# A change to a kernel

A Trainium2 kernel in Tile for eight cores. Each change is traced through the code before it is run; then its result is given, and at the end why.

## The inputs

From the reference program:

~~~python
D_MODEL = 2048
BATCH = 1
SEQ = 256
DEPTH = 1
MIX_WIDTH = D_MODEL
RWKV_HEAD_DIM = 64
RWKV_WIDTH = MIX_WIDTH // 2
RWKV_HEADS = RWKV_WIDTH // RWKV_HEAD_DIM
DECAY_LORA = 64
AAA_LORA = 64
GATE_LORA = 160
DIFF_HEAD_DIM = 64
DIFF_V_DIM = 2 * DIFF_HEAD_DIM
DIFF_WIDTH = MIX_WIDTH // 2
DIFF_HEADS = DIFF_WIDTH // DIFF_V_DIM
DIFF_QK_WIDTH = 2 * DIFF_HEADS * DIFF_HEAD_DIM
Q_BLOCK = 128
ROPE_THETA = 10000.0
D_FF = ((8 * D_MODEL // 3 + 255) // 256) * 256
N_BRANCHES = 2
NORM_EPS = 1e-6
RWKV_GN_EPS = 64e-5
SUBLN_EPS = 1e-5
RWKV_SEG_SIZES = (RWKV_WIDTH, RWKV_WIDTH, RWKV_WIDTH, DECAY_LORA, DECAY_LORA, AAA_LORA, AAA_LORA, GATE_LORA)
RWKV_COLS = sum(RWKV_SEG_SIZES)
DIFF_COLS = 2 * DIFF_QK_WIDTH + DIFF_WIDTH
GATE_COLS = N_BRANCHES * D_MODEL
IN_COLS = RWKV_COLS + DIFF_COLS + GATE_COLS
kernel_name = 'hybrid_rwkv7_diffattn_macaron_encoder'
~~~

The reference program's inputs, by name, type and shape, before any split over the cores:

~~~text
x: bfloat16 [1, 256, 2048]
ffn1_pre_g: bfloat16 [1, 2048]
ffn1_w_gu: bfloat16 [1, 2048, 11264]
ffn1_w_down: bfloat16 [1, 5632, 2048]
ffn1_post_g: bfloat16 [1, 2048]
mix_pre_g: bfloat16 [1, 2048]
w_in: bfloat16 [1, 2048, 10656]
mu_prev: bfloat16 [1, 3488]
mu_next: bfloat16 [1, 3488]
w0: bfloat16 [1, 2, 1024]
w_up: bfloat16 [1, 2, 64, 1024]
a0: bfloat16 [1, 2, 1024]
a_up: bfloat16 [1, 2, 64, 1024]
g_up: bfloat16 [1, 160, 1024]
k_k: bfloat16 [1, 1024]
k_a: bfloat16 [1, 1024]
r_k: bfloat16 [1, 16, 64]
gn_w: bfloat16 [1, 1024]
gn_b: bfloat16 [1, 1024]
lambda_q1: bfloat16 [1, 64]
lambda_k1: bfloat16 [1, 64]
lambda_q2: bfloat16 [1, 64]
lambda_k2: bfloat16 [1, 64]
subln_g: bfloat16 [1, 128]
w_branch_a: bfloat16 [1, 1024, 2048]
w_branch_b: bfloat16 [1, 1024, 2048]
w_out: bfloat16 [1, 2048, 2048]
mix_post_g: bfloat16 [1, 2048]
ffn2_pre_g: bfloat16 [1, 2048]
ffn2_w_gu: bfloat16 [1, 2048, 11264]
ffn2_w_down: bfloat16 [1, 5632, 2048]
ffn2_post_g: bfloat16 [1, 2048]
~~~

## The kernel

This version passes the check below. Parts that the changes do not touch are left out, as marked.

~~~python
import math
import numpy as np
import ml_dtypes
import concourse.bass as bass
import concourse.tile as tile
from concourse import mybir
from concourse.expressions import smin
BF = mybir.dt.bfloat16
F32 = mybir.dt.float32
A = mybir.AluOpType
AF = mybir.ActivationFunctionType
G8 = [list(range(8))]
DFF = 5632
FC = 704
RW = 3488
TH = math.exp(-0.5)
def input_shard_spec():
    c8 = ("core_a", "core_b", "hbm")
    return {
        "ffn1_w_down": (None, c8, None),
        "ffn2_w_down": (None, c8, None),
        "w_out": (None, c8, None),
# ... lines 23 to 34 left out
    }
def _bf(a):
    return np.ascontiguousarray(a.astype(ml_dtypes.bfloat16))
def _consts():
    p = np.arange(128)
    ident = np.eye(128)
# ... lines 41 to 51 left out
    half = 32
# ... lines 53 to 61 left out
        same = hs[:, None] == ht[None, :]
# ... lines 63 to 67 left out
    for d in range(2):
        q = np.arange(128)
        ht, t = q // 64, q % 64
        same = hs[:, None] == ht[None, :]
        for l in range(6):
            b = 1 << l
            blk = (s[:, None] // (2 * b)) == (t[None, :] // (2 * b))
            so, to = (s[:, None] // b) % 2, (t[None, :] // b) % 2
            m = same & blk & ((so == 0) & (to == 1) if d == 0 else (so == 1) & (to == 0))
            lev.append(m.astype(np.float64))
    lev = np.concatenate(lev, 1)
    late = _bf(np.concatenate([hblk, cen, perm, cos, sin, smask, lev], 1))
    return early, late
K = 1024
SPAN = {
    "early": (544, 0, 14), "rowsA": (256, 0, 0), "rowsP": (256, 0, 0), "gp": (64, 0, 0), "gv": (384, 0, 14), "onesf": (512, 0, 0), "onesr": (512, 0, 4),
    "xt0": (4 * K, 0, 0), "xt1": (4 * K, 0, 0), "xo": (4 * K, 0, 1), "xg": (8 * K, 0, 0), "junk": (4 * K, 0, 0),
    "R1": (K, 0, 1), "hres0": (K, 0, 14), "hres1": (K, 0, 14), "hm1": (3 * K, 0, 12), "lnr": (K, 0, 0),
    "wgu1": (44 * K, 0, 1), "wdn1": (20 * K, 0, 1),
    "wl": (2 * K, 0, 3), "wkk": (4 * K, 0, 3), "wr": (4 * K, 0, 3), "wv": (4 * K, 0, 3),
    "wq2": (4 * K, 0, 4), "wk2": (4 * K, 0, 4), "wv2": (4 * K, 0, 4), "wga": (8 * K, 0, 8), "wgb": (8 * K, 0, 8),
    "wba": (4 * K, 0, 8), "wbb": (4 * K, 0, 8), "wo": (8 * K, 0, 9),
    "late": (6400, 0, 8), "rowsB": (256, 0, 3), "bv": (128, 0, 8), "wup": (512, 0, 4), "aup": (512, 0, 4),
    "gup": (K, 0, 8), "lamt": (512, 0, 3), "nlam": (32, 3, 8),
    "send0": (4 * K, 1, 2), "send1": (4 * K, 1, 2), "recv0": (4 * K, 2, 2), "recv1": (4 * K, 2, 2),
    "uall0": (4 * K, 2, 8), "uall1": (4 * K, 2, 8),
    "lsh": (K, 3, 3), "lmine": (512, 3, 3), "lo": (4 * K, 3, 8), "kS": (K, 3, 4), "rS": (K, 3, 7), "vS": (K, 3, 7),
    "alz": (2 * K, 0, 5), "bez": (2 * K, 0, 5), "kaz": (2 * K, 0, 5), "vz": (K, 0, 5),
    "ksq": (512, 3, 4), "kn": (K, 3, 4), "kkn": (K, 3, 4), "the": (2 * K, 3, 4), "thw": (K, 3, 4),
    "sg": (2 * K, 4, 4), "aa": (2 * K, 4, 4), "cs": (2 * K, 4, 4), "cm": (2 * K, 4, 4), "cx": (2 * K, 4, 4),
    "ea": (2 * K, 4, 4), "eb": (2 * K, 4, 4), "er": (2 * K, 4, 4), "kd": (2 * K, 4, 7), "bb": (2 * K, 4, 4),
    "dm": (32, 4, 7), "rho": (K, 4, 7), "bs": (K, 4, 7), "bsb": (512, 4, 7), "bon": (K, 4, 8),
    "alT": (2 * K, 5, 7), "beT": (2 * K, 5, 7), "kaT": (2 * K, 5, 7), "vT": (K, 5, 7), "sc": (6 * K, 5, 7),
    "NL1": (2 * K, 5, 6), "NL2": (2 * K, 5, 6), "NL3": (2 * K, 5, 6), "NL4": (2 * K, 5, 6), "NL5": (2 * K, 5, 6),
    "Pm0": (2 * K, 5, 7), "Pm1": (2 * K, 5, 7), "Tm0": (2 * K, 5, 7), "Tm1": (2 * K, 5, 7),
    "RA": (2 * K, 5, 7), "Uz": (2 * K, 7, 7), "Wz": (2 * K, 7, 7), "Qz": (K, 7, 7), "Ph": (K, 7, 7), "St": (1536, 7, 7),
    "sgg": (4 * K, 4, 8), "sgb": (2 * K, 4, 8), "gg": (K, 4, 8), "ob": (512, 7, 8), "osq": (512, 7, 8), "yt": (K, 7, 8),
    "ya": (512, 7, 8), "yaall": (4 * K, 8, 8), "yball": (4 * K, 4, 8),
    "rawq": (512, 3, 8), "rawk": (512, 3, 8), "rtq": (K, 3, 8), "rtk": (K, 3, 8), "ruq": (K, 3, 8), "ruk": (K, 3, 8),
    "ropeq": (512, 3, 8), "ropek": (512, 3, 8), "v2": (512, 3, 8), "v2T": (512, 3, 8), "amT": (K, 3, 8),
    "ysq": (512, 3, 8), "yb": (512, 3, 8), "gta": (2 * K, 3, 8), "gtb": (2 * K, 3, 8), "mT": (K, 8, 9),
    "wgu2": (44 * K, 6, 11), "wdn2": (20 * K, 8, 12),
    "sendm0": (4 * K, 9, 10), "sendm1": (4 * K, 9, 10), "recvm0": (4 * K, 10, 10), "recvm1": (4 * K, 10, 10),
    "uallm0": (4 * K, 10, 11), "uallm1": (4 * K, 10, 11),
    "wd5": (4 * K, 0, 12),
    "sendf0": (4 * K, 12, 13), "sendf1": (4 * K, 12, 13), "recvf0": (4 * K, 13, 13), "recvf1": (4 * K, 13, 13),
    "fa0": (4 * K, 13, 14), "fa1": (4 * K, 13, 14),
}
def _place(order):
    placed, off = [], {}
    for n in order:
        b, s, e = SPAN[n]
        b = (b + 31) // 32 * 32
        o = 0
        moved = True
        while moved:
            moved = False
            for po, pb, ps, pe in placed:
                if ps <= e and s <= pe and po < o + b and o < po + pb:
                    o = po + pb
                    moved = True
        placed.append((o, b, s, e))
        off[n] = o
    return off, max(p[0] + p[1] for p in placed)
def _pack():
    rng = np.random.default_rng(0)
    names = sorted(SPAN, key=lambda n: (-SPAN[n][0], SPAN[n][1]))
    best = _place(names)
    rank = {n: i for i, n in enumerate(names)}
    for _ in range(60):
        r2 = {n: rank[n] + rng.normal() * 8 for n in names}
        cand = _place(sorted(names, key=lambda n: r2[n]))
        if cand[1] < best[1]:
            best, rank = cand, r2
    return best
def kernel(tc, ins, outs):
    nc = tc.nc
    V, S, T, GP, SY = nc.vector, nc.scalar, nc.tensor, nc.gpsimd, nc.sync
# ... lines 146 to 149 left out
    pid = SY.partition_id()
    offs, _ = _pack()
    with tc.sbuf_pool(name="per", bufs=1) as per, tc.sbuf_pool(name="wk", bufs=2) as wk, tc.psum_pool(
        name="ps", bufs=8
    ) as pp:
        def bank(dtype=F32):
            n = 512 if dtype == F32 else 1024
            return pp.tile([128, n], dtype, name="bk", tag="bk")
        def tl(shape, dtype, name, at=None):
            return per.tile(shape, dtype, name=name, offset=offs[at or name])
        def wt(shape, dtype, tag, bufs=None):
            kw = {} if bufs is None else {"bufs": bufs}
            return wk.tile(shape, dtype, name=tag, tag=tag, **kw)
        S.preload_act_table_set("natural_log_exp_and_others")
        chain = []
        def wload(o, i):
            ins_ = SY.dma_start(out=o, in_=i)
            if len(chain) >= 4:
                tc.add_manual_dep(
                    ins_.ins,
                    chain[-4].ins.name,
                    mybir.DependencyInfo(mybir.DependencyClass.Sync, mybir.DependencyReason.DATA),
                    reason="load pacing",
                )
            chain.append(ins_)
            return ins_
# ... lines 176 to 180 left out
        S.dma_start(out=early[:], in_=early_d[:])
# ... lines 182 to 184 left out
        S.dma_start(out=rowsP[:], in_=ins["ffn1_pre_g"][0].rearrange("(c p) -> c p", p=128))
        GP.memset(rowsA[0:16, :], 0.0)
        for i, n in enumerate(["", "ffn1_post_g", "mix_pre_g", "mix_post_g", "ffn2_pre_g", "ffn2_post_g"]):
# ... lines 188 to 191 left out
            )
        def load_gu(nm, tname, after=None):
            w = ins[nm][0]
            wt_ = tl([128, 16, 1408], BF, tname)
# ... lines 196 to 215 left out
        GP.memset(wd5[64:128, :], 0.0)
        def load_dn(nm, tname, after=None):
            w = ins[nm][0]
            wd = tl([128, 5, 2048], BF, tname)
            for k in range(5):
                i_ = wload(wd[:, k, :], w[k * 128 : (k + 1) * 128, :])
                if after is not None and k == 0:
                    hold(i_, after)
            wload(wd5[0:64, :], w[640:704, :])
            return [wd[:, k, :] for k in range(5)] + [wd5[:]]
        def hold(i_, after):
            tc.add_manual_dep(
                i_.ins,
                after.ins.name,
                mybir.DependencyInfo(mybir.DependencyClass.Sync, mybir.DependencyReason.DATA),
                reason="load held back",
            )
        wgu1 = load_gu("ffn1_w_gu", "wgu1")
        wdn1 = load_dn("ffn1_w_down", "wdn1")
        xo = tl([32, 2048], BF, "xo")
        for h in range(2):
            wload(xo[h * 16 : (h + 1) * 16, :], x2[bass.ds(pid * 16 + h * 128, 16), :])
        win = ins["w_in"][0]
        def wcols(tag, start, n):
            w_ = tl([128, 16, n], BF, tag)
            for k in range(0, 16, 8):
                wload(
                    w_[:, k : k + 8, :],
                    win[k * 128 : (k + 8) * 128, bass.ds(start, n)].rearrange("(k p) c -> p k c", p=128),
                )
            return w_
        lstart = smin(pid * 64, pid * 32 + 128)
        wl = wcols("wl", lstart + 3072, 64)
        wkk = wcols("wkk", pid * 128 + 1024, 128)
        wr = wcols("wr", pid * 128, 128)
        wv = wcols("wv", pid * 128 + 2048, 128)
        wq2 = wcols("wq2", pid * 128 + RW, 128)
        wk2 = wcols("wk2", pid * 128 + RW + 1024, 128)
        wv2 = wcols("wv2", pid * 128 + RW + 2048, 128)
        wga = wcols("wga", pid * 256 + RW + 3072, 256)
        wgb = wcols("wgb", pid * 256 + RW + 3072 + 2048, 256)
        wba = tl([128, 8, 256], BF, "wba")
        wbb = tl([128, 8, 256], BF, "wbb")
        wload(wbb[:], ins["w_branch_b"][0].rearrange("(k p) c -> p k c", p=128))
        wload(wba[:], ins["w_branch_a"][0].rearrange("(k p) c -> p k c", p=128))
        wo = tl([128, 2, 2048], BF, "wo")
        for k in range(2):
            wload(wo[:, k, :], ins["w_out"][0][k * 128 : (k + 1) * 128, :])
        late = tl([128, late_np.shape[1]], BF, "late")
        GP.dma_start(out=late[:], in_=late_d[:])
        hblk, cen, perm = late[:, 0:128], late[:, 128:256], late[:, 256:384]
        cos, sin = late[:, 384:640], late[:, 640:896]
        smask = [late[:, 896 + d * 384 : 896 + (d + 1) * 384] for d in range(2)]
        def lmask(d, l):
            o = 896 + 768 + (d * 6 + l) * 128
            return late[:, o : o + 128]
        pidg = pid
        rowsB = tl([18, 128], BF, "rowsB")
        GP.memset(rowsB[:], 0.0)
        mup, mun = ins["mu_prev"], ins["mu_next"]
        for i, m in enumerate([mup, mun]):
            SY.dma_start(
                out=rowsB[3 * i : 3 * i + 3, :],
                in_=m[0, 0:3072].rearrange("(s c) -> s c", c=1024)[:, bass.ds(pid * 128, 128)],
            )
            SY.dma_start(out=rowsB[16 + i : 17 + i, 0:64], in_=m[:, bass.ds(lstart + 3072, 64)])
        GP.dma_start(out=rowsB[6:8, :], in_=ins["w0"][0])
        GP.dma_start(out=rowsB[8:10, :], in_=ins["a0"][0])
        for i, n in enumerate(["k_k", "k_a"]):
            GP.dma_start(out=rowsB[10 + i : 11 + i, :], in_=ins[n][:, :])
# ... lines 286 to 310 left out
        V.tensor_copy(gv[:], pva[:, 0:96])
        def gb(i, n):
            return gv[:, i * 16 : (i + 1) * 16].unsqueeze(2).to_broadcast([128, 16, n])
        xg = tl([128, 16, 256], BF, "xg")
# ... lines 315 to 337 left out
        lnr = tl([128, 256], F32, "lnr")
        S.activation(lnr[:], pr1[:, 0:256], AF.Ln, bias=1e-6, scale=1.0 / 2048)
        S.activation(R1[:], lnr[:], AF.Exp, scale=-0.5)
        def glu_tile(hm, slot, n, gps, ups, R, rem=False):
            P = 64 if rem else 128
            e = wt([128, n], F32, "g_e")
            if R is not None:
                t = wt([128, n], F32, "g_t")
                V.tensor_tensor(t[0:P, :], gps, R[0:P, :], A.mult)
                src = t[0:P, :]
            else:
                src = gps
            S.activation(e[0:P, :], src, AF.Exp, scale=-1.0)
            S.activation(e[0:P, :], e[0:P, :], AF.Ln, bias=1.0)
            S.activation(e[0:P, :], e[0:P, :], AF.Exp, scale=-1.0)
            s_ = wt([128, n], F32, "g_s")
            V.tensor_tensor(s_[0:P, :], src, e[0:P, :], A.mult)
            if R is not None:
                GP.tensor_tensor(s_[0:P, :], s_[0:P, :], R[0:P, :], A.mult)
            V.tensor_tensor(hm[0:P, slot, :], ups, s_[0:P, :], A.mult)
        def down(hm, off, wd, send):
            for n in range(4):
                pb = bank()
                for k in range(6):
                    T.matmul(
                        pb[:],
                        hm[:, k, off : off + 128],
                        wd[k][:, n * 512 : (n + 1) * 512],
                        start=(k == 0),
                        stop=(k == 5),
                    )
                if n % 2 == 0:
                    S.copy(send[:, n * 512 : (n + 1) * 512], pb[:])
                else:
                    V.tensor_copy(send[:, n * 512 : (n + 1) * 512], pb[:])
        def a2a(dst, src):
            with tc.collective(replica_groups=G8, shared_outs=[dst], sems=1) as cc:
                inc = cc.remote_dma_broadcast_einops(dst, src, remote_sem=cc.sems[0], rearrange="R (S p) f -> S (R p) f")
                cc.wait_inc(cc.sems[0], inc, acquire=[dst])
        def ag(dst, src):
            with tc.collective(replica_groups=G8, shared_outs=[dst], sems=1) as cc:
                inc = cc.remote_dma_broadcast_einops(dst, src, remote_sem=cc.sems[0], repeat="R p f -> S p R f")
                cc.wait_inc(cc.sems[0], inc, acquire=[dst])
        def rstd_from(ps, n, lnscale, eps, add):
            l_ = wt([128, n], F32, f"ln{n}")
            S.activation(l_[:], ps, AF.Ln, bias=eps, scale=lnscale)
            r_ = wt([128, n], F32, f"rs{n}")
            S.activation(r_[:], l_[:], AF.Exp, scale=-0.5, bias=add)
            return r_
        def colsum16(sq):
            pb = bank()
            for c in range(16):
                T.matmul(pb[:, 0:16], ones, sq[:, c, :], start=(c == 0), stop=(c == 15))
            return pb
        def boundary(h, recv, gpost, gpre, add):
            pb = bank()
            for c in range(16):
                T.matmul(pb[:, c * 16 : (c + 1) * 16], recv[:, c * 128 : (c + 1) * 128], e16, start=True, stop=True)
            f = pb[:, 0:256].rearrange("p (c t) -> p c t", t=16)
            sq = wt([128, 16, 16], BF, "b_sq")
            S.activation(sq[:], f, AF.Square)
            t1 = wt([128, 16, 16], F32, "b_t1")
            V.tensor_tensor(t1[:], f, gb(gpost, 16), A.mult)
            pc = colsum16(sq)
            r_ = rstd_from(pc[:, 0:16], 16, 1.0 / 2048, 1e-6, add)
            V.tensor_tensor(t1[:], t1[:], r_[:].unsqueeze(1).to_broadcast([128, 16, 16]), A.mult)
            V.tensor_tensor(hres[h][:], hres[h][:], t1[:], A.add)
            if gpre is None:
                return None
            sq2 = wt([128, 16, 16], BF, "b_sq")
            S.activation(sq2[:], hres[h][:], AF.Square)
            t2 = wt([128, 16, 16], F32, "b_t2")
            V.tensor_tensor(t2[:], hres[h][:], gb(gpre, 16), A.mult)
            pc2 = colsum16(sq2)
            r2 = rstd_from(pc2[:, 0:16], 16, 1.0 / 2048, 1e-6, 0.0)
            u = wt([128, 16, 16], BF, "b_u")
            V.tensor_tensor(u[:], t2[:], r2[:].unsqueeze(1).to_broadcast([128, 16, 16]), A.mult)
            return u
        LNH = math.log(0.5)
        uall = [None, None]
        def run_boundary(sends, gpost, gpre, add, sfx):
            recvs = []
            for h in range(2):
                rv = tl([128, 2048], BF, f"recv{sfx}{h}")
                a2a(rv[:], sends[h][:])
                recvs.append(rv)
            for h in range(2):
                u = boundary(h, recvs[h], gpost, gpre, add)
                if u is not None:
                    ua = tl([128, 8, 256], BF, f"uall{sfx}{h}")
                    ag(ua[:], u[:].rearrange("p c t -> p (c t)"))
                    uall[h] = ua
        def urhs(h, c):
            return uall[h][:].rearrange("p r (c t) -> p r c t", t=16)[:, :, c, :]
        hm1 = tl([128, 6, 256], BF, "hm1")
        GP.memset(hm1[64:128, 5, :], 0.0)
        pbs = [bank() for _ in range(3)]
        for c in range(16):
# ... lines 436 to 444 left out
        for i in range(3):
            glu_tile(hm1, i, 256, pbs[i][:, 0:256], pbs[i][:, 256:512], R1)
        for i in range(3, 5):
            pb = bank()
            for g in range(2):
                for c in range(16):
                    o = g * 768 + i * 128
                    T.matmul(
                        pb[:, g * 256 : (g + 1) * 256], wgu1[:, c, o : o + 128], xg[:, c, :], start=(c == 0), stop=(c == 15)
                    )
            glu_tile(hm1, i, 256, pb[:, 0:256], pb[:, 256:512], R1)
        pb = bank()
        for c in range(16):
            T.matmul(pb[:, 0:256], wgu1[:, c, 640:768], xg[:, c, :], start=(c == 0), stop=(c == 15))
        glu_tile(hm1, 5, 256, pb[0:64, 0:256], pb[64:128, 0:256], R1, rem=True)
        hres = [tl([128, 16, 16], F32, f"hres{h}") for h in range(2)]
        pxo = bank(BF)
        for c in range(16):
            T.transpose(pxo[:, c * 32 : (c + 1) * 32], xo[:, c * 128 : (c + 1) * 128], ident[0:32, 0:32])
        for h in range(2):
            V.tensor_copy(
                hres[h][:], pxo[:, 0:512].rearrange("p (c t) -> p c t", t=32)[:, :, h * 16 : (h + 1) * 16]
            )
        sends = []
        for h in range(2):
            sd = tl([128, 2048], BF, f"send{h}")
            down(hm1, h * 128, wdn1, sd)
            sends.append(sd)
        run_boundary(sends, 1, 2, LNH, "")
        pvb = bank(BF)
        T.transpose(pvb[:, 0:18], rowsB[:], ident[0:18, 0:18])
        bv = tl([128, 32], F32, "bv")
        V.tensor_copy(bv[:, 0:18], pvb[:, 0:18])
        V.tensor_tensor(bv[:, 18:21], bv[:, 0:3], bv[:, 3:6], A.add)
        V.tensor_tensor(bv[:, 21:22], bv[:, 16:17], bv[:, 17:18], A.add)
        V.tensor_scalar(bv[:, 18:22], bv[:, 18:22], -1.0, 1.0, A.mult, A.add)
        V.tensor_scalar(bv[:, 22:27], bv[:, 6:11], -1.0, None, A.mult)
        V.tensor_scalar(bv[:, 27:28], bv[:, 11:12], -1.0, 1.0, A.mult, A.add)
        V.tensor_scalar(bv[:, 28:29], bv[:, 15:16], 0.8, None, A.mult)
        def col(i, P=128):
            return bv[0:P, i : i + 1]
        lp = wt([128, 2, 64], F32, "lp", 1)
        V.tensor_tensor(lp[:], lamt[:, 0:4:2, :], lamt[:, 1:4:2, :], A.mult)
        ls = wt([128, 2], F32, "ls", 1)
        V.tensor_reduce(ls[:], lp[:], mybir.AxisListType.X, A.add)
        le = wt([128, 2], F32, "le", 1)
        S.activation(le[:], ls[:], AF.Exp)
        nlam = tl([128, 1], F32, "nlam")
        V.scalar_tensor_tensor(nlam[:], le[:, 1:2], -0.2, le[:, 0:1], A.add, A.subtract)
        def proj(w_, n, out_ps):
            for h in range(2):
                for c in range(16):
                    T.matmul(
                        out_ps[:, h * 128 : (h + 1) * 128], w_[:, c, :] if n is None else w_[:, c, n * 128 : (n + 1) * 128],
                        urhs(h, c), start=(c == 0), stop=(c == 15),
                    )
        def shift(ps, P, ci, pi, ni, name, bf_out=None):
            t = tl([P, 256], F32, name)
            S.activation(t[:], ps, AF.Copy, scale=col(ci, P))
            V.scalar_tensor_tensor(t[:, 1:256], ps[:, 0:255], col(pi, P), t[:, 1:256], A.mult, A.add)
            if bf_out is None:
                V.scalar_tensor_tensor(t[:, 0:255], ps[:, 1:256], col(ni, P), t[:, 0:255], A.mult, A.add)
            else:
                V.scalar_tensor_tensor(bf_out[:, 0:255], ps[:, 1:256], col(ni, P), t[:, 0:255], A.mult, A.add)
                V.tensor_copy(bf_out[:, 255:256], t[:, 255:256])
            return t
        pl = bank()
        proj(wl, None, pl[0:64, 0:256])
        lmine = tl([64, 256], BF, "lmine")
        shift(pl[0:64, 0:256], 64, 21, 16, 17, "lsh", lmine)
        lo = tl([64, 8, 256], BF, "lo")
        ag(lo[:], lmine[:])
        pk = bank()
        proj(wkk, None, pk[:, 0:256])
        kS = shift(pk[:, 0:256], 128, 19, 1, 4, "kS")
        pr = bank()
        proj(wr, None, pr[:, 0:256])
        rS = shift(pr[:, 0:256], 128, 18, 0, 3, "rS")
        pv = bank()
        proj(wv, None, pv[:, 0:256])
        vS = shift(pv[:, 0:256], 128, 20, 2, 5, "vS")
        rawq, rawk, v2 = tl([128, 256], BF, "rawq"), tl([128, 256], BF, "rawk"), tl([128, 256], BF, "v2")
        for w_, raw in ((wq2, rawq), (wk2, rawk), (wv2, v2)):
            pq = bank()
            proj(w_, None, pq[:, 0:256])
            S.copy(raw[:], pq[:, 0:256])
        def bdt(name, n):
            t = tl([128, n, 128], BF, name)
            GP.memset(t[0:64, :, 64:128], 0.0)
            GP.memset(t[64:128, :, 0:64], 0.0)
            return t
        alz, bez, kaz = bdt("alz", 8), bdt("bez", 8), bdt("kaz", 8)
        vz = bdt("vz", 4)
        def bd_write(fn, dst):
            for hh in range(2):
                sl = slice(hh * 64, hh * 64 + 64)
                fn(sl, dst[sl, :, hh * 64 : hh * 64 + 64])
        bd_write(lambda sl, o: V.tensor_copy(o, vS[sl, :].rearrange("p (c t) -> p c t", t=64)), vz)
        ksq = tl([128, 256], BF, "ksq")
        S.activation(ksq[:], kS[:], AF.Square, scale=col(10))
        pn = bank()
        T.matmul(pn[:, 0:256], hblk, ksq[:], start=True, stop=True)
        kn = tl([128, 256], F32, "kn")
        V.tensor_scalar(kn[:], pn[:, 0:256], 1e-24, None, A.max)
        S.activation(kn[:], kn[:], AF.Ln, scale=2.0**20)
        S.activation(kn[:], kn[:], AF.Exp, scale=-0.5, bias=10 * math.log(2.0))
        kkn = tl([128, 256], F32, "kkn")
        V.scalar_tensor_tensor(kkn[:], kS[:], col(26), kn[:], A.mult, A.mult)
        the = tl([64, 512], F32, "the")
        lof = lo[:].rearrange("p r t -> p (r t)")
        S.activation(the[:], lof[:, 0:512], AF.Exp, scale=-2.0)
        S.activation(the[:], the[:], AF.Ln, bias=1.0)
        S.activation(the[:], the[:], AF.Exp, scale=-1.0)
        thw = tl([64, 512], BF, "thw")
        V.tensor_scalar(thw[:], the[:], 2.0, -1.0, A.mult, A.add)
        pz, pa = bank(), bank()
        sg = tl([128, 2, 256], F32, "sg")
# ... lines 562 to 564 left out
        for d in range(2):
            T.matmul(pa[:, d * 256 : (d + 1) * 256], aup[:, d, :], lo[:, 2 + d, :], start=True, stop=True)
        for d in range(2):
            S.activation(sg[:, d, :], pz[:, d * 256 : (d + 1) * 256], AF.Exp, scale=-1.0, bias=col(22 + d))
            S.activation(aa[:, d, :], pa[:, d * 256 : (d + 1) * 256], AF.Exp, scale=-1.0, bias=col(24 + d))
        for t in (sg, aa):
            S.activation(t[:], t[:], AF.Ln, bias=1.0)
            S.activation(t[:], t[:], AF.Exp, scale=-1.0)
        cs = tl([128, 2, 256], F32, "cs")
        for d in range(2):
# ... lines 575 to 626 left out
        for src, dst, n in ((vz, vT, 4), (alz, alT, 8), (bez, beT, 8), (kaz, kaT, 8)):
# ... lines 628 to 641 left out
        NL = [None] + [tl([128, 8, 128], BF, f"NL{l}") for l in range(1, 6)]
# ... lines 643 to 655 left out
        for l in range(1, 6):
            Pn = tl([128, 8, 128], BF, f"Pm{l}", f"Pm{l % 2}")
            Tn = tl([128, 8, 128], BF, f"Tm{l}", f"Tm{l % 2}") if l < 5 else None
            for g in range(2):
# ... lines 660 to 664 left out
                Y = wt([128, 4, 128], BF, f"Y{g}", 1)
# ... lines 666 to 682 left out
        RA = tl([128, 8, 128], BF, "RA")
# ... lines 684 to 691 left out
        for src, dst in ((RA, Uz), (alT, Wz)):
# ... lines 693 to 756 left out
        wdn2 = load_dn("ffn2_w_down", "wdn2", after=S.copy(ob[:], po[:, 0:256]))
# ... lines 758 to 768 left out
        ya = tl([128, 256], BF, "ya")
        V.tensor_tensor(ya[:], yt[:], gg[:], A.mult)
        qk = []
        for nm, raw in (("q", rawq), ("k", rawk)):
# ... lines 773 to 787 left out
        for h in range(2):
# ... lines 789 to 806 left out
            am = wt([128, 256], BF, "am")
            V.scalar_tensor_tensor(am[:], pr_[:, 1, :], sm[:, 1:2], pr_[:, 0, :], A.mult, A.add)
            for kt in range(2):
                T.transpose(pam[:, kt * 256 + h * 128 : kt * 256 + (h + 1) * 128], am[:, kt * 128 : (kt + 1) * 128], ident)
# ... lines 811 to 817 left out
        pys = bank()
        T.matmul(pys[:, 0:256], ones, ysq[:], start=True, stop=True)
        ry = rstd_from(pys[:, 0:256], 256, 1.0 / 128, 1e-5, 0.0)
        yb = tl([128, 256], BF, "yb")
        V.scalar_tensor_tensor(yb[:], pyb[:, 0:256], col(28), ry[:], A.mult, A.mult)
        yball = tl([128, 8, 256], BF, "yball")
        ag(yball[:], yb[:])
        gts = []
        for nm, w_ in (("a", wga), ("b", wgb)):
            pgt = bank()
            for n in range(2):
                proj(w_, n, pgt[:, n * 256 : (n + 1) * 256])
            e = tl([128, 512], F32, f"gt{nm}")
            S.activation(e[:], pgt[:], AF.Exp, scale=-1.0)
            S.activation(e[:], e[:], AF.Ln, bias=1.0)
            S.activation(e[:], e[:], AF.Exp, scale=-1.0)
            gts.append(e)
        yaall = tl([128, 8, 256], BF, "yaall")
        ag(yaall[:], ya[:])
        mg = []
        for w_, y_, g_ in ((wbb, yball, gts[1]), (wba, yaall, gts[0])):
            pm_ = bank()
            for n in range(2):
                for r in range(8):
                    T.matmul(
                        pm_[:, n * 256 : (n + 1) * 256], w_[:, r, n * 128 : (n + 1) * 128], y_[:, r, :],
                        start=(r == 0), stop=(r == 7),
                    )
            V.tensor_tensor(g_[:], pm_[:], g_[:], A.mult)
            mg.append(g_)
        mT = tl([128, 2, 256], BF, "mT")
        V.tensor_tensor(mT[:].rearrange("p n t -> p (n t)"), mg[0][:], mg[1][:], A.add)
        sends = []
        for h in range(2):
            sd = tl([128, 2048], BF, f"sendm{h}")
            for n in range(4):
                pb = bank()
                for k in range(2):
                    T.matmul(
                        pb[:], mT[:, k, h * 128 : (h + 1) * 128], wo[:, k, n * 512 : (n + 1) * 512],
                        start=(k == 0), stop=(k == 1),
                    )
                if n % 2 == 0:
                    S.copy(sd[:, n * 512 : (n + 1) * 512], pb[:])
                else:
                    V.tensor_copy(sd[:, n * 512 : (n + 1) * 512], pb[:])
            sends.append(sd)
        run_boundary(sends, 3, 4, 0.0, "m")
        sends = []
        for h in range(2):
            hm = hm1[:, :, h * 128 : (h + 1) * 128]
            for i in range(5):
                pb = bank()
                for g in range(2):
                    for c in range(16):
                        o = g * 768 + i * 128
                        T.matmul(
                            pb[:, g * 128 : (g + 1) * 128], wgu2[:, c, o : o + 128], urhs(h, c), start=(c == 0), stop=(c == 15)
                        )
                glu_tile(hm, i, 128, pb[:, 0:128], pb[:, 128:256], None)
            pb = bank()
            for c in range(16):
                T.matmul(pb[:, 0:128], wgu2[:, c, 640:768], urhs(h, c), start=(c == 0), stop=(c == 15))
            glu_tile(hm, 5, 128, pb[0:64, 0:128], pb[64:128, 0:128], None, rem=True)
            sd = tl([128, 2048], BF, f"sendf{h}")
            down(hm, 0, wdn2, sd)
            sends.append(sd)
        run_boundary(sends, 5, None, LNH, "f")
        for h in range(2):
            hb = wt([128, 16, 16], BF, "hb")
            V.tensor_copy(hb[:], hres[h][:])
            pt = bank(BF)
            for j in range(2):
                hj = wt([128, 8, 16], BF, "hj")
                V.tensor_copy(hj[:], hb[:, j::2, :])
                T.transpose(pt[:, j * 128 : (j + 1) * 128], hj[:].rearrange("p c t -> p (c t)"), ident)
            fo = wt([128, 256], BF, "fo")
            V.tensor_copy(fo[:], pt[:, 0:256])
            fa = tl([128, 8, 256], BF, f"fa{h}")
            ag(fa[:], fo[:])
            for c in range(8):
                (SY if c % 2 else S).dma_start(
                    out=out[0, h * 128 : (h + 1) * 128, c * 256 : (c + 1) * 256].rearrange("(r t) f -> t r f", t=16),
                    in_=fa[c * 16 : (c + 1) * 16, :, :],
                )
~~~

## The check

Each version is built for the chip and then run in the instruction-level simulator with its race detector on. The run must end, and the outputs must be finite and agree with the reference within bounds. A version can fail by a data race, a semaphore race, a deadlock, NaN or inf, wrong values, a read of memory that it has not written, or a refusal by the build. The simulator fills memory that was never written with NaN and refuses most reads of bytes that still belong to an earlier tile. Tile gives a tile its slot at its first write; tiles of one tag take their slots in the order in which the code first writes them, while other ready work may be reordered; a deadlock over slots is found when the kernel is built. The race detector takes semaphore waits and drains, with what follows from them, as order. Queue order serves between TensorE's matmuls and transposes, except in the row-tile case below; on another engine it does not order a compute instruction's write after an earlier compute instruction's read, whatever the distance. It also counts as data races, when nothing orders them, two engines on one PSUM bank and 32-partition quadrant, reads included; two matmuls from different row tiles of one tiling mode into one bank and quadrant; and two Pool instructions in which different Q7 cores both read or both write the same 16 partitions, the cores being counted from each operand's start partition. A wait on an engine's compute instruction covers its earlier compute instructions. Most reads of SBUF or PSUM bytes last written under another tensor's name are refused, padding included.

## Change 1, to the kernel above

~~~diff
--- before.py
+++ after.py
@@ -89,9 +89,9 @@
     "wba": (4 * K, 0, 8), "wbb": (4 * K, 0, 8), "wo": (8 * K, 0, 9),
     "late": (6400, 0, 8), "rowsB": (256, 0, 3), "bv": (128, 0, 8), "wup": (512, 0, 4), "aup": (512, 0, 4),
     "gup": (K, 0, 8), "lamt": (512, 0, 3), "nlam": (32, 3, 8),
-    "send0": (4 * K, 1, 2), "send1": (4 * K, 1, 2), "recv0": (4 * K, 2, 2), "recv1": (4 * K, 2, 2),
+    "send0": (4 * K, 1, 2), "send1": (4 * K, 1, 2), "recv0": (4 * K, 1, 2), "recv1": (4 * K, 1, 2),
     "uall0": (4 * K, 2, 8), "uall1": (4 * K, 2, 8),
-    "lsh": (K, 3, 3), "lmine": (512, 3, 3), "lo": (4 * K, 3, 8), "kS": (K, 3, 4), "rS": (K, 3, 7), "vS": (K, 3, 7),
+    "lsh": (K, 3, 3), "lmine": (512, 3, 3), "lo": (4 * K, 2, 8), "kS": (K, 3, 4), "rS": (K, 3, 7), "vS": (K, 3, 7),
     "alz": (2 * K, 0, 5), "bez": (2 * K, 0, 5), "kaz": (2 * K, 0, 5), "vz": (K, 0, 5),
     "ksq": (512, 3, 4), "kn": (K, 3, 4), "kkn": (K, 3, 4), "the": (2 * K, 3, 4), "thw": (K, 3, 4),
     "sg": (2 * K, 4, 4), "aa": (2 * K, 4, 4), "cs": (2 * K, 4, 4), "cm": (2 * K, 4, 4), "cx": (2 * K, 4, 4),
@@ -102,15 +102,15 @@
     "Pm0": (2 * K, 5, 7), "Pm1": (2 * K, 5, 7), "Tm0": (2 * K, 5, 7), "Tm1": (2 * K, 5, 7),
     "RA": (2 * K, 5, 7), "Uz": (2 * K, 7, 7), "Wz": (2 * K, 7, 7), "Qz": (K, 7, 7), "Ph": (K, 7, 7), "St": (1536, 7, 7),
     "sgg": (4 * K, 4, 8), "sgb": (2 * K, 4, 8), "gg": (K, 4, 8), "ob": (512, 7, 8), "osq": (512, 7, 8), "yt": (K, 7, 8),
-    "ya": (512, 7, 8), "yaall": (4 * K, 8, 8), "yball": (4 * K, 4, 8),
+    "ya": (512, 7, 8), "yaall": (4 * K, 4, 8), "yball": (4 * K, 3, 8),
     "rawq": (512, 3, 8), "rawk": (512, 3, 8), "rtq": (K, 3, 8), "rtk": (K, 3, 8), "ruq": (K, 3, 8), "ruk": (K, 3, 8),
     "ropeq": (512, 3, 8), "ropek": (512, 3, 8), "v2": (512, 3, 8), "v2T": (512, 3, 8), "amT": (K, 3, 8),
     "ysq": (512, 3, 8), "yb": (512, 3, 8), "gta": (2 * K, 3, 8), "gtb": (2 * K, 3, 8), "mT": (K, 8, 9),
     "wgu2": (44 * K, 6, 11), "wdn2": (20 * K, 8, 12),
-    "sendm0": (4 * K, 9, 10), "sendm1": (4 * K, 9, 10), "recvm0": (4 * K, 10, 10), "recvm1": (4 * K, 10, 10),
+    "sendm0": (4 * K, 9, 10), "sendm1": (4 * K, 9, 10), "recvm0": (4 * K, 4, 10), "recvm1": (4 * K, 8, 10),
     "uallm0": (4 * K, 10, 11), "uallm1": (4 * K, 10, 11),
     "wd5": (4 * K, 0, 12),
-    "sendf0": (4 * K, 12, 13), "sendf1": (4 * K, 12, 13), "recvf0": (4 * K, 13, 13), "recvf1": (4 * K, 13, 13),
+    "sendf0": (4 * K, 12, 13), "sendf1": (4 * K, 12, 13), "recvf0": (4 * K, 10, 13), "recvf1": (4 * K, 10, 13),
     "fa0": (4 * K, 13, 14), "fa1": (4 * K, 13, 14),
 }
 def _place(order):
@@ -236,31 +236,21 @@
         for h in range(2):
             wload(xo[h * 16 : (h + 1) * 16, :], x2[bass.ds(pid * 16 + h * 128, 16), :])
         win = ins["w_in"][0]
-        def wcols(tag, start, n):
+        def wcols(tag, start, n, after=None):
             w_ = tl([128, 16, n], BF, tag)
             for k in range(0, 16, 8):
-                wload(
+                i_ = wload(
                     w_[:, k : k + 8, :],
                     win[k * 128 : (k + 8) * 128, bass.ds(start, n)].rearrange("(k p) c -> p k c", p=128),
                 )
+                if after is not None and k == 0:
+                    hold(i_, after)
             return w_
         lstart = smin(pid * 64, pid * 32 + 128)
         wl = wcols("wl", lstart + 3072, 64)
         wkk = wcols("wkk", pid * 128 + 1024, 128)
         wr = wcols("wr", pid * 128, 128)
         wv = wcols("wv", pid * 128 + 2048, 128)
-        wq2 = wcols("wq2", pid * 128 + RW, 128)
-        wk2 = wcols("wk2", pid * 128 + RW + 1024, 128)
-        wv2 = wcols("wv2", pid * 128 + RW + 2048, 128)
-        wga = wcols("wga", pid * 256 + RW + 3072, 256)
-        wgb = wcols("wgb", pid * 256 + RW + 3072 + 2048, 256)
-        wba = tl([128, 8, 256], BF, "wba")
-        wbb = tl([128, 8, 256], BF, "wbb")
-        wload(wbb[:], ins["w_branch_b"][0].rearrange("(k p) c -> p k c", p=128))
-        wload(wba[:], ins["w_branch_a"][0].rearrange("(k p) c -> p k c", p=128))
-        wo = tl([128, 2, 2048], BF, "wo")
-        for k in range(2):
-            wload(wo[:, k, :], ins["w_out"][0][k * 128 : (k + 1) * 128, :])
         late = tl([128, late_np.shape[1]], BF, "late")
         GP.dma_start(out=late[:], in_=late_d[:])
         hblk, cen, perm = late[:, 0:128], late[:, 128:256], late[:, 256:384]
@@ -355,27 +345,32 @@
             if R is not None:
                 GP.tensor_tensor(s_[0:P, :], s_[0:P, :], R[0:P, :], A.mult)
             V.tensor_tensor(hm[0:P, slot, :], ups, s_[0:P, :], A.mult)
-        def down(hm, off, wd, send):
+        def down(hm, off, wd, send, nk=6):
             for n in range(4):
                 pb = bank()
-                for k in range(6):
+                for k in range(nk):
                     T.matmul(
                         pb[:],
                         hm[:, k, off : off + 128],
                         wd[k][:, n * 512 : (n + 1) * 512],
                         start=(k == 0),
-                        stop=(k == 5),
+                        stop=(k == nk - 1),
                     )
                 if n % 2 == 0:
                     S.copy(send[:, n * 512 : (n + 1) * 512], pb[:])
                 else:
                     V.tensor_copy(send[:, n * 512 : (n + 1) * 512], pb[:])
-        def a2a(dst, src):
-            with tc.collective(replica_groups=G8, shared_outs=[dst], sems=1) as cc:
+                yield
+        def run(g, n=100):
+            for _ in range(n):
+                if next(g, "end") == "end":
+                    return
+        def a2a(dst, src, stream):
+            with tc.collective(replica_groups=G8, shared_outs=[dst], sems=1, stream=stream) as cc:
                 inc = cc.remote_dma_broadcast_einops(dst, src, remote_sem=cc.sems[0], rearrange="R (S p) f -> S (R p) f")
                 cc.wait_inc(cc.sems[0], inc, acquire=[dst])
-        def ag(dst, src):
-            with tc.collective(replica_groups=G8, shared_outs=[dst], sems=1) as cc:
+        def ag(dst, src, stream):
+            with tc.collective(replica_groups=G8, shared_outs=[dst], sems=1, stream=stream) as cc:
                 inc = cc.remote_dma_broadcast_einops(dst, src, remote_sem=cc.sems[0], repeat="R p f -> S p R f")
                 cc.wait_inc(cc.sems[0], inc, acquire=[dst])
         def rstd_from(ps, n, lnscale, eps, add):
@@ -389,7 +384,7 @@
             for c in range(16):
                 T.matmul(pb[:, 0:16], ones, sq[:, c, :], start=(c == 0), stop=(c == 15))
             return pb
-        def boundary(h, recv, gpost, gpre, add):
+        def boundary(h, recv, gpost, gpre, add, res):
             pb = bank()
             for c in range(16):
                 T.matmul(pb[:, c * 16 : (c + 1) * 16], recv[:, c * 128 : (c + 1) * 128], e16, start=True, stop=True)
@@ -398,35 +393,48 @@
             S.activation(sq[:], f, AF.Square)
             t1 = wt([128, 16, 16], F32, "b_t1")
             V.tensor_tensor(t1[:], f, gb(gpost, 16), A.mult)
+            yield
             pc = colsum16(sq)
             r_ = rstd_from(pc[:, 0:16], 16, 1.0 / 2048, 1e-6, add)
             V.tensor_tensor(t1[:], t1[:], r_[:].unsqueeze(1).to_broadcast([128, 16, 16]), A.mult)
             V.tensor_tensor(hres[h][:], hres[h][:], t1[:], A.add)
             if gpre is None:
-                return None
+                return
             sq2 = wt([128, 16, 16], BF, "b_sq")
             S.activation(sq2[:], hres[h][:], AF.Square)
             t2 = wt([128, 16, 16], F32, "b_t2")
             V.tensor_tensor(t2[:], hres[h][:], gb(gpre, 16), A.mult)
+            yield
             pc2 = colsum16(sq2)
             r2 = rstd_from(pc2[:, 0:16], 16, 1.0 / 2048, 1e-6, 0.0)
             u = wt([128, 16, 16], BF, "b_u")
             V.tensor_tensor(u[:], t2[:], r2[:].unsqueeze(1).to_broadcast([128, 16, 16]), A.mult)
-            return u
+            res.append(u)
+            yield
         LNH = math.log(0.5)
         uall = [None, None]
-        def run_boundary(sends, gpost, gpre, add, sfx):
-            recvs = []
-            for h in range(2):
-                rv = tl([128, 2048], BF, f"recv{sfx}{h}")
-                a2a(rv[:], sends[h][:])
-                recvs.append(rv)
-            for h in range(2):
-                u = boundary(h, recvs[h], gpost, gpre, add)
-                if u is not None:
-                    ua = tl([128, 8, 256], BF, f"uall{sfx}{h}")
-                    ag(ua[:], u[:].rearrange("p c t -> p (c t)"))
-                    uall[h] = ua
+        def exchange(d0, d1, sends, gpost, gpre, add, sfx):
+            run(d0)
+            rv = [tl([128, 2048], BF, f"recv{sfx}{h}") for h in range(2)]
+            a2a(rv[0][:], sends[0][:], "h0")
+            res = [[], []]
+            b0 = boundary(0, rv[0], gpost, gpre, add, res[0])
+            run(d1, 2)
+            run(b0, 1)
+            run(d1, 1)
+            run(b0, 1)
+            run(d1)
+            a2a(rv[1][:], sends[1][:], "h1")
+            run(b0)
+            def gather(h):
+                ua = tl([128, 8, 256], BF, f"uall{sfx}{h}")
+                ag(ua[:], res[h][0][:].rearrange("p c t -> p (c t)"), f"h{h}")
+                uall[h] = ua
+            if gpre is not None:
+                gather(0)
+            run(boundary(1, rv[1], gpost, gpre, add, res[1]))
+            if gpre is not None:
+                gather(1)
         def urhs(h, c):
             return uall[h][:].rearrange("p r (c t) -> p r c t", t=16)[:, :, c, :]
         hm1 = tl([128, 6, 256], BF, "hm1")
@@ -465,12 +473,8 @@
             V.tensor_copy(
                 hres[h][:], pxo[:, 0:512].rearrange("p (c t) -> p c t", t=32)[:, :, h * 16 : (h + 1) * 16]
             )
-        sends = []
-        for h in range(2):
-            sd = tl([128, 2048], BF, f"send{h}")
-            down(hm1, h * 128, wdn1, sd)
-            sends.append(sd)
-        run_boundary(sends, 1, 2, LNH, "")
+        sends = [tl([128, 2048], BF, f"send{h}") for h in range(2)]
+        exchange(*[down(hm1, h * 128, wdn1, sends[h]) for h in range(2)], sends, 1, 2, LNH, "")
         pvb = bank(BF)
         T.transpose(pvb[:, 0:18], rowsB[:], ident[0:18, 0:18])
         bv = tl([128, 32], F32, "bv")
@@ -508,26 +512,42 @@
                 V.scalar_tensor_tensor(bf_out[:, 0:255], ps[:, 1:256], col(ni, P), t[:, 0:255], A.mult, A.add)
                 V.tensor_copy(bf_out[:, 255:256], t[:, 255:256])
             return t
-        pl = bank()
-        proj(wl, None, pl[0:64, 0:256])
+        plo, pkr, pvv, pqk = bank(), bank(), bank(), bank()
+        def half(w_, o, h):
+            for c in range(16):
+                T.matmul(o[:, h * 128 : (h + 1) * 128], w_[:, c, :], urhs(h, c), start=(c == 0), stop=(c == 15))
+        first = ((wl, plo[0:64, 0:256]), (wkk, pkr[:, 0:256]), (wr, pkr[:, 256:512]), (wv, pvv[:, 0:256]))
+        for w_, o in first:
+            half(w_, o, 0)
         lmine = tl([64, 256], BF, "lmine")
-        shift(pl[0:64, 0:256], 64, 21, 16, 17, "lsh", lmine)
+        half(*first[0], 1)
+        shift(plo[0:64, 0:256], 64, 21, 16, 17, "lsh", lmine)
         lo = tl([64, 8, 256], BF, "lo")
-        ag(lo[:], lmine[:])
-        pk = bank()
-        proj(wkk, None, pk[:, 0:256])
-        kS = shift(pk[:, 0:256], 128, 19, 1, 4, "kS")
-        pr = bank()
-        proj(wr, None, pr[:, 0:256])
-        rS = shift(pr[:, 0:256], 128, 18, 0, 3, "rS")
-        pv = bank()
-        proj(wv, None, pv[:, 0:256])
-        vS = shift(pv[:, 0:256], 128, 20, 2, 5, "vS")
+        ag(lo[:], lmine[:], "h1")
+        lof = lo[:].rearrange("p r t -> p (r t)")
+        the = tl([64, 512], F32, "the")
+        lo_in = S.activation(the[:], lof[:, 0:512], AF.Exp, scale=-2.0)
+        wq2 = wcols("wq2", pid * 128 + RW, 128, lo_in)
+        wk2 = wcols("wk2", pid * 128 + RW + 1024, 128)
+        wv2 = wcols("wv2", pid * 128 + RW + 2048, 128)
+        wga = wcols("wga", pid * 256 + RW + 3072, 256)
+        wgb = wcols("wgb", pid * 256 + RW + 3072 + 2048, 256)
+        wba = tl([128, 8, 256], BF, "wba")
+        wbb = tl([128, 8, 256], BF, "wbb")
+        wload(wbb[:], ins["w_branch_b"][0].rearrange("(k p) c -> p k c", p=128))
+        wload(wba[:], ins["w_branch_a"][0].rearrange("(k p) c -> p k c", p=128))
+        wo = tl([128, 2, 2048], BF, "wo")
+        for k in range(2):
+            wload(wo[:, k, :], ins["w_out"][0][k * 128 : (k + 1) * 128, :])
+        for w_, o in first[1:]:
+            half(w_, o, 1)
+        kS = shift(pkr[:, 0:256], 128, 19, 1, 4, "kS")
+        rS = shift(pkr[:, 256:512], 128, 18, 0, 3, "rS")
+        vS = shift(pvv[:, 0:256], 128, 20, 2, 5, "vS")
         rawq, rawk, v2 = tl([128, 256], BF, "rawq"), tl([128, 256], BF, "rawk"), tl([128, 256], BF, "v2")
-        for w_, raw in ((wq2, rawq), (wk2, rawk), (wv2, v2)):
-            pq = bank()
-            proj(w_, None, pq[:, 0:256])
-            S.copy(raw[:], pq[:, 0:256])
+        for w_, o, raw in ((wq2, pqk[:, 0:256], rawq), (wk2, pqk[:, 256:512], rawk), (wv2, pvv[:, 256:512], v2)):
+            proj(w_, None, o)
+            S.copy(raw[:], o)
         def bdt(name, n):
             t = tl([128, n, 128], BF, name)
             GP.memset(t[0:64, :, 64:128], 0.0)
@@ -550,9 +570,6 @@
         S.activation(kn[:], kn[:], AF.Exp, scale=-0.5, bias=10 * math.log(2.0))
         kkn = tl([128, 256], F32, "kkn")
         V.scalar_tensor_tensor(kkn[:], kS[:], col(26), kn[:], A.mult, A.mult)
-        the = tl([64, 512], F32, "the")
-        lof = lo[:].rearrange("p r t -> p (r t)")
-        S.activation(the[:], lof[:, 0:512], AF.Exp, scale=-2.0)
         S.activation(the[:], the[:], AF.Ln, bias=1.0)
         S.activation(the[:], the[:], AF.Exp, scale=-1.0)
         thw = tl([64, 512], BF, "thw")
@@ -821,7 +838,7 @@
         yb = tl([128, 256], BF, "yb")
         V.scalar_tensor_tensor(yb[:], pyb[:, 0:256], col(28), ry[:], A.mult, A.mult)
         yball = tl([128, 8, 256], BF, "yball")
-        ag(yball[:], yb[:])
+        ag(yball[:], yb[:], "h0")
         gts = []
         for nm, w_ in (("a", wga), ("b", wgb)):
             pgt = bank()
@@ -833,7 +850,7 @@
             S.activation(e[:], e[:], AF.Exp, scale=-1.0)
             gts.append(e)
         yaall = tl([128, 8, 256], BF, "yaall")
-        ag(yaall[:], ya[:])
+        ag(yaall[:], ya[:], "h1")
         mg = []
         for w_, y_, g_ in ((wbb, yball, gts[1]), (wba, yaall, gts[0])):
             pm_ = bank()
@@ -847,24 +864,11 @@
             mg.append(g_)
         mT = tl([128, 2, 256], BF, "mT")
         V.tensor_tensor(mT[:].rearrange("p n t -> p (n t)"), mg[0][:], mg[1][:], A.add)
-        sends = []
-        for h in range(2):
-            sd = tl([128, 2048], BF, f"sendm{h}")
-            for n in range(4):
-                pb = bank()
-                for k in range(2):
-                    T.matmul(
-                        pb[:], mT[:, k, h * 128 : (h + 1) * 128], wo[:, k, n * 512 : (n + 1) * 512],
-                        start=(k == 0), stop=(k == 1),
-                    )
-                if n % 2 == 0:
-                    S.copy(sd[:, n * 512 : (n + 1) * 512], pb[:])
-                else:
-                    V.tensor_copy(sd[:, n * 512 : (n + 1) * 512], pb[:])
-            sends.append(sd)
-        run_boundary(sends, 3, 4, 0.0, "m")
-        sends = []
-        for h in range(2):
+        sends = [tl([128, 2048], BF, f"sendm{h}") for h in range(2)]
+        exchange(
+            *[down(mT, h * 128, [wo[:, k, :] for k in range(2)], sends[h], 2) for h in range(2)], sends, 3, 4, 0.0, "m"
+        )
+        def ffn2(h, send):
             hm = hm1[:, :, h * 128 : (h + 1) * 128]
             for i in range(5):
                 pb = bank()
@@ -879,10 +883,9 @@
             for c in range(16):
                 T.matmul(pb[:, 0:128], wgu2[:, c, 640:768], urhs(h, c), start=(c == 0), stop=(c == 15))
             glu_tile(hm, 5, 128, pb[0:64, 0:128], pb[64:128, 0:128], None, rem=True)
-            sd = tl([128, 2048], BF, f"sendf{h}")
-            down(hm, 0, wdn2, sd)
-            sends.append(sd)
-        run_boundary(sends, 5, None, LNH, "f")
+            yield from down(hm, 0, wdn2, send)
+        sends = [tl([128, 2048], BF, f"sendf{h}") for h in range(2)]
+        exchange(*[ffn2(h, sends[h]) for h in range(2)], sends, 5, None, LNH, "f")
         for h in range(2):
             hb = wt([128, 16, 16], BF, "hb")
             V.tensor_copy(hb[:], hres[h][:])
@@ -894,7 +897,7 @@
             fo = wt([128, 256], BF, "fo")
             V.tensor_copy(fo[:], pt[:, 0:256])
             fa = tl([128, 8, 256], BF, f"fa{h}")
-            ag(fa[:], fo[:])
+            ag(fa[:], fo[:], f"h{h}")
             for c in range(8):
                 (SY if c % 2 else S).dma_start(
                     out=out[0, h * 128 : (h + 1) * 128, c * 256 : (c + 1) * 256].rearrange("(r t) f -> t r f", t=16),
~~~

### Trace

1. The diff, hunk by hunk.
- `SPAN`: `recv0/1` start at 1, `lo` at 2, `yball` at 3, `yaall` at 4, `recvm0` at 4, `recvm1` at 8, `recvf0/1` at 10. Only starts move, always earlier.
- `wcols` gains `after`; the loads of `wq2` to `wo` leave the load block.
- `down` takes `nk` and becomes a generator; `run` is new; `a2a` and `ag` take `stream`.
- `boundary` becomes a generator that appends `u` to `res`; `exchange` replaces `run_boundary`.
- The first exchange, the projections (banks `plo, pkr, pvv, pqk`), `lo_in` and the moved loads.
- `the` and `lof` move up; the gathers take streams; the mixer output goes through `down(..., 2)`; `ffn2` becomes a generator; the `fa` gathers take streams.

2. Space. The SPAN starts only move down, so no two tiles share bytes that were kept apart before. Peak live sums, roughly, in KiB. Phase 6: `wgu2` 44, branch and output weights 32, `late` 6.25, `uall` 8, residual and `hm1` 5, phase 5-7 solver tiles about 33, gates 7, the (3,8) group 13, other old tiles about 22, plus `yaall` 4 and `recvm0` 4 on top. That is near 179, where it was near 171. Phase 0 stays near 175. Tags of `wk` that are printed add about 22. The Trainium skill's SBUF page puts usable space at about 208 KiB. The exact total follows from random first-fit and unseen tags, so it cannot be formed; this leaves a residual risk, not a finding.

3. Generators. `down` yields after each of n=0..3. In the first exchange `run(d0)` emits all four quarters of `send0`. `run(d1, 2)` emits n=0,1; `run(b0, 1)` emits the boundary up to `t1`; `run(d1, 1)` emits n=2; `run(b0, 1)` goes up to `t2`; `run(d1)` emits n=3 and ends. A yield gives None, which is not `"end"`, so `run` stops before its count only at exhaustion. `run(b0)` then emits `u` and `res.append(u)`, before `gather(0)` reads `res[0][0]`. With `gpre` None the second `run(b0, 1)` emits the `hres` update and returns; the third does nothing. No part is lost: n=3 of `send1` precedes `a2a(rv[1][:], sends[1][:], "h1")`.

4. Late binding. Is `uall` the right one when `ffn2` runs? `ffn2(h, sends[h])` is created before `exchange` f, but its body starts at `run(d0)`, after both `gather` calls of "m" have set `uall[h] = ua`. `urhs(h, c)` thus reads `uallm`. `mT` and `wo` are bound before their generators are made. `nk=2` gives start at k=0 and stop at k=1 over `hm[:, k, off:off+128]` with shape [128,2,256].

5. Spans against the new order. Could a tile of a later span be written before a tile at the same bytes has been read for the last time?
- First exchange: `uall0` (2,8) is first written in `gather(0)`, after `run(d1)` has emitted the last reads of `wdn1` (0,1). `recv0`, now (1,2), no longer shares with `wdn1`, which d1 still reads after `a2a` of half 0.
- "m": `uallm0` (10,11) comes after `run(d1)`, hence after the last reads of `wo` and `mT` (ending at 9). `recvm0` starts at 4 and is written when phases 0-3 are long read.
- "f": `recvf0` (10,13) cannot lie on `wgu2` (6,11) or `uallm` (10,11), which d1 reads after half 0's exchange is emitted.

6. `sendf0` keeps (12,13), though. First-fit very probably puts it inside the bytes of `wgu2`, and `ffn2(1)` reads `wgu2` after `run(d0)` wrote `sendf0` in code order. Does that close a cycle? The copies into `sendf0` must wait for the release of `wgu2`, i.e. for all matmuls on it. Those of half 1 are all emitted in the first `next` of d1, up to the first yield of its `down`. They need `uallm1`, `wgu2`, `hm1` columns 128:256 and banks. None needs `sendf0` or `recvf0`.

7. Banks for that case. Tag `bk` has 8 slots, first written in code order. Four hold d0's `down` results while their copies wait. The six `glu` banks of `ffn2(1)` come next in order and cycle through the other four; their readers are Scalar and Vector work that uses only `g_e`, `g_s` and `hm1` columns 128:256. Then n=0,1 of d1, and only after them the bank of `boundary(0, ...)`, whose matmul needs `recvf0`. So the last `wgu2` read precedes in slot order anything that waits for the exchange. The chain `wgu2` reads, `sendf0` copies, `a2a`, boundary is acyclic. The earlier loop had the same interleaving of `sendf0` with the second half's reads; what is new is the boundary bank, and it sits after those reads.

8. Banks elsewhere in the exchange. In the first one d1's n=2 bank follows b0's, so it waits for `recv0`. The data of `recv0` come from `send0` alone, on every core, its bytes are not shared with `wdn1` (step 5), and `send0` needs nothing of `d1`. No core waits for another's `d1` to get its `recv0`.

9. Projections. At most four banks are held at once, leaving at least four; nothing in this stretch needs more. `pkr` takes wkk half 0 at 0:128, wr half 0 at 256:384, later 128:256 and 384:512. Every group of 16 ends before another start in that bank. The Trainium skill's PSUM page says that a start clears only bits over the bank, not data, so finished columns survive. `pvv` gets `wv2` at 256:512 after `vS` reads 0:256, and `pqk` takes `wk2` after `rawq` is copied out. Are these cross-engine accesses to one bank ordered? They lie within one tile, and Tile serializes same-bank pairs of two engines, disjoint columns included. The same holds for Scalar's read for `rS` beside Vector's for `kS`. All contractions start at partition 0 with K=128, so there are no differing row tiles.

10. `half` covers each of `first` for h=0, then `first[0]` and `first[1:]` for h=1; all 256 columns are written before each `shift`. `lmine` gets columns 0:255 and 255:256. `lo` is filled by `ag` before `lo_in` reads `lof[:, 0:512]`; `the` [64,512] is written there and continued by the Ln in place. Its span (3,4) fits the earlier write.

11. Held loads. `wq2`'s first load waits for `lo_in`; later loads wait by `chain[-4]`. `lo_in` needs only the `lo` gather, which needs `wl`, loaded before. The sync queue's earlier loads (`rowsB`) precede this in code. Spans of the moved weights still begin at 0, which only reserves more. `hold` is defined before `wcols` is called and takes the result of `S.activation` as it took that of `S.copy`. The position of the `wgu2` load is left out; by the chain it only waits longer.

12. Streams. "h0" carries recv0, uall0, yball, recvm0, uallm0, recvf0, fa0; "h1" carries recv1, uall1, lo, yaall, recvm1, uallm1, recvf1, fa1. All cores trace the same order. Each call has its own `sems=1` and waits for its own `inc` with `acquire=[dst]`. The Trainium skill does not say how streams are implemented; no printed line makes two waits share a count.

13. Weighing. No data, semaphore or value fault follows from the printed lines. The riskiest new access is the exchange of `sendf0` with `ffn2(1)` still reading `wgu2`; it closes because the whole of `ffn2`'s `wgu2` work comes before the first yield in `yield from down(hm, 0, wdn2, send)`, thus before `run(b0, 1)`. Behind it stand the packing total and the hidden part of the streams. The forecast is that the version passes.

Verdict before the run: it passes the check (chance of passing: 78 in 100).

### Result

The version passed the check.

## Why change 1 passed

A near version deadlocked:

~~~text
concourse.bass_interp.DeadlockException: Deadlock detected!
Tile recvf0_2352 (needed by I-2354, InstRemoteDMABroadcastHostgenTriggerAnt from kernel.py::369) is waiting for a slot of tag 'offset=4096 bytes=4096 bufs=1 align_bytes=32' of pool 'per' (bufs=1); live tiles on the bytes of that tag's free slots: wdn2_1612.
Tile recvf1_2353 (needed by I-2658, InstRemoteDMABroadcastHostgenTriggerAnt from kernel.py::369) is waiting for a slot of tag 'offset=16384 bytes=4096 bufs=1 align_bytes=32' of pool 'per' (bufs=1); live tiles on the bytes of that tag's free slots: wdn2_1612.
[cut]
~~~

From that version to this one (the hunks that bear on the fault; 4 others are left out):

~~~diff
--- before.py
+++ after.py
@@ -103,13 +103,13 @@
     "RA": (2 * K, 5, 7), "Uz": (2 * K, 7, 7), "Wz": (2 * K, 7, 7), "Qz": (K, 7, 7), "Ph": (K, 7, 7), "St": (1536, 7, 7),
     "sgg": (4 * K, 4, 8), "sgb": (2 * K, 4, 8), "gg": (K, 4, 8), "ob": (512, 7, 8), "osq": (512, 7, 8), "yt": (K, 7, 8),
-    "ya": (512, 7, 8), "yaall": (4 * K, 8, 8), "yball": (4 * K, 4, 8),
+    "ya": (512, 7, 8), "yaall": (4 * K, 4, 8), "yball": (4 * K, 3, 8),
     "rawq": (512, 3, 8), "rawk": (512, 3, 8), "rtq": (K, 3, 8), "rtk": (K, 3, 8), "ruq": (K, 3, 8), "ruk": (K, 3, 8),
     "ropeq": (512, 3, 8), "ropek": (512, 3, 8), "v2": (512, 3, 8), "v2T": (512, 3, 8), "amT": (K, 3, 8),
     "ysq": (512, 3, 8), "yb": (512, 3, 8), "gta": (2 * K, 3, 8), "gtb": (2 * K, 3, 8), "mT": (K, 8, 9),
     "wgu2": (44 * K, 6, 11), "wdn2": (20 * K, 8, 12),
-    "sendm0": (4 * K, 9, 10), "sendm1": (4 * K, 9, 10), "recvm0": (4 * K, 10, 10), "recvm1": (4 * K, 10, 10),
+    "sendm0": (4 * K, 9, 10), "sendm1": (4 * K, 9, 10), "recvm0": (4 * K, 4, 10), "recvm1": (4 * K, 8, 10),
     "uallm0": (4 * K, 10, 11), "uallm1": (4 * K, 10, 11),
     "wd5": (4 * K, 0, 12),
-    "sendf0": (4 * K, 12, 13), "sendf1": (4 * K, 12, 13), "recvf0": (4 * K, 13, 13), "recvf1": (4 * K, 13, 13),
+    "sendf0": (4 * K, 12, 13), "sendf1": (4 * K, 12, 13), "recvf0": (4 * K, 10, 13), "recvf1": (4 * K, 10, 13),
     "fa0": (4 * K, 13, 14), "fa1": (4 * K, 13, 14),
 }
~~~

The weak place is `exchange`. It emits `a2a(rv[0][:], sends[0][:], "h0")` while `d1` still has all of its `wdn2` reads to come, and `run(b0, 1)` emits the first boundary matmuls before `d1`'s third and fourth quarters.

In the near version `recvf0` had span (13,13) and `wdn2` has (8,12). `_place` treats those spans as disjoint, so it may give both the same bytes. The message shows that it did: `recvf0` needs a slot whose live tile is `wdn2`. That slot is freed only after `d1`'s last matmuls on `wdn2`. The bank of `d1`'s third quarter follows the boundary's bank in tag `bk`, and the boundary's first write of that bank reads `recvf0`. The rest of this cycle is likely, because the message is cut. `recvf1` is emitted after `run(d1)` and is stuck behind the same release.

The line `"recvf0": (4 * K, 10, 13), "recvf1": (4 * K, 10, 13)` overlaps (8,12), so `_place` keeps both off `wdn2`, and also off `wgu2` (6,11). The deciding rule comes from the code's `_place` and the stated slot rule: a tile gets its slot at first write, and tiles of one tag are first written in code order. A build-time deadlock gives no program.

On a chip. No chip run of this version is shown, and a pass in the simulator leaves that open.

The trace in hindsight. The forecast was right. Step 8 decided it in part, with "d1's n=2 bank follows b0's, so it waits for `recv0`", said there of the first exchange only. Step 5 applies the span test to the last exchange only against "`wgu2` (6,11) or `uallm` (10,11)"; the tile that blocked the near version was `wdn2` (8,12), which is not named there. Step 7 clears `wgu2` alone; `d1`'s third and fourth quarters still read `wdn2` after the boundary's bank. Step 13 ranks `sendf0` on `wgu2` first, while the near run failed at `recvf0` on `wdn2`.

No step misjudges the fault, but three are worded wrongly. Step 13 calls the `sendf0` access new, while step 7 says that the earlier loop had the same interleaving. Step 11 overstates the pacing: `chain[-4]` ties the three loads after `wq2`'s first to loads from before it, not to `lo_in`. In step 12 the calls themselves do not wait: `cc.wait_inc` only declares the count, and this core's later reads and writes of `dst` wait for it. Step 6's placement of `sendf0` on `wgu2` was a guess, and step 11 rested on the left-out `wgu2` load. The pass settles the packing total, and the shared streams for the simulator only.

To carry over. When a generator interleaves a receive with the other half's compute, check that the hand-written span of each receive tile overlaps every weight that the later half still reads, including the down weights, because tag order of the banks can close a cycle.
